# A change to a kernel

A Trainium2 kernel in Tile for eight cores. Each change is traced through the code before it is run; then its result is given, and at the end why.

## The inputs

From the reference program:

~~~python
D_MODEL = 1024
BATCH = 1
SEQ = 256
DEPTH = 2
CHUNK = 64
Q_BLOCK = 128
HEAD_DIM = 64
FOX_HEADS = 8
SB_HEADS = 8
FOX_WIDTH = FOX_HEADS * HEAD_DIM
SB_WIDTH = SB_HEADS * HEAD_DIM
BRANCH_WIDTH = FOX_WIDTH
N_BRANCHES = 2
IN_WIDTH = 3 * FOX_WIDTH + FOX_HEADS + 3 * SB_WIDTH + N_BRANCHES * D_MODEL
PEER_HEADS = 8
PEER_DK = 128
N_KEYS = 128
N_EXPERTS = N_KEYS * N_KEYS
PEER_TOPK = 16
PEER_BLOCK = 128
EPS = 1e-6
kernel_name = "hybrid_fox_stickbreak_peer_adaln"
_drawn_inputs = setup_float32
def setup_float32(seed: int = 0) -> dict:
    key = jax.random.key(0)
    ks = jax.random.split(key, 18)
    D = D_MODEL
    def nrm(k, shape, s):
        return jax.random.normal(k, shape, jnp.float32) * s
    return {
        "x": nrm(ks[0], (BATCH, SEQ, D), 1.0),
        "c": nrm(ks[1], (BATCH, D), 1.0),
        "ada_w": nrm(ks[2], (DEPTH, D, 6 * D), 0.5 * D ** -0.5),
        "ada_b": nrm(ks[3], (DEPTH, 6 * D), 0.02),
        "attn_norm": 1.0 + nrm(ks[4], (DEPTH, D), 0.02),
        "ffn_norm": 1.0 + nrm(ks[5], (DEPTH, D), 0.02),
        "w_in": nrm(ks[6], (DEPTH, D, IN_WIDTH), D ** -0.5),
        "fox_bf": jnp.linspace(1.0, 5.0, FOX_HEADS, dtype=jnp.float32)[None, :]
                  + nrm(ks[7], (DEPTH, FOX_HEADS), 0.1),
        "fox_q_gain": 1.0 + nrm(ks[8], (DEPTH, HEAD_DIM), 0.02),
        "fox_k_gain": 1.0 + nrm(ks[9], (DEPTH, HEAD_DIM), 0.02),
        "w_branch": nrm(ks[10], (DEPTH, N_BRANCHES, BRANCH_WIDTH, D), BRANCH_WIDTH ** -0.5),
        "w_out": nrm(ks[11], (DEPTH, D, D), D ** -0.5),
        "peer_wq": nrm(ks[12], (DEPTH, D, PEER_HEADS * PEER_DK), D ** -0.5),
        "peer_k1": nrm(ks[13], (DEPTH, PEER_HEADS, N_KEYS, PEER_DK // 2), (PEER_DK // 2) ** -0.5),
        "peer_k2": nrm(ks[14], (DEPTH, PEER_HEADS, N_KEYS, PEER_DK // 2), (PEER_DK // 2) ** -0.5),
        "peer_u": nrm(ks[15], (DEPTH, N_EXPERTS, D), D ** -0.5),
        "peer_v": nrm(ks[16], (DEPTH, N_EXPERTS, D), 1.0),
    }
def setup_float32(seed=0):
    import zlib
    import numpy as np
    out = dict(_drawn_inputs(seed))
    spreads = {}
    factors = {'attn_norm': 3.087, 'fox_q_gain': 5.63, 'fox_k_gain': 5.832}
    for name, (base, spread) in spreads.items():
        noise = np.random.default_rng([zlib.crc32(name.encode()), seed]).standard_normal(out[name].shape)
        drawn = base * np.exp(spread * noise) if base else spread * noise
        out[name] = __import__('jax').numpy.asarray(drawn.astype(out[name].dtype))
    for name, factor in factors.items():
        out[name] = (out[name] * factor).astype(out[name].dtype)
    return out
def setup_inputs():
    return {k: jnp.asarray(v).astype(jnp.bfloat16) for k, v in setup_float32(0).items()}
~~~

## The kernel

This version passes the check below.

~~~python
import numpy as np
import concourse.bass as bass
import concourse.tile as tile
from concourse import mybir
ACT = mybir.ActivationFunctionType
ALU = mybir.AluOpType
AX = mybir.AxisListType
F32 = mybir.dt.float32
BF16 = mybir.dt.bfloat16
F16 = mybir.dt.float16
U32 = mybir.dt.uint32
I32 = mybir.dt.int32
GROUPS = [list(range(8))]
EPS = 1e-6
NEG = -1.0e30
LOW = 400
def input_shard_spec():
    eight = ("core_a", "core_b", "hbm")
    return {
        "ada_w": (None, eight, None),
        "peer_wq": (None, None, eight),
        "peer_k1": (None, eight, None, None),
        "peer_k2": (None, eight, None, None),
        "w_branch": (None, None, None, eight),
        "w_out": (None, None, eight),
        "peer_u": (None, eight, None),
        "peer_v": (None, eight, None),
    }
def _constants():
    p = np.arange(128)
    ident = np.eye(128)
    foxmask = np.concatenate([np.zeros((128, 128)), np.where(p[None, :] > p[:, None], NEG, 0.0)], 1)
    tri = (p[:, None] <= p[None, :]).astype(np.float64)
    lneg = -(p[:, None] >= p[None, :]).astype(np.float64)
    strict = (p[:, None] < p[None, :]).astype(np.float64)
    m01 = np.concatenate([strict, np.ones((128, 128)), strict], 1)
    mneg = np.where(m01 > 0, 0.0, NEG)
    iota16 = np.tile(np.arange(16), (128, 1))
    cols = [ident, foxmask, tri, lneg, m01, mneg, iota16]
    offs, o = [], 0
    for c in cols:
        offs.append((o, c.shape[1]))
        o += c.shape[1]
    return np.concatenate(cols, 1).astype(np.float32), offs
def kernel(tc, ins, outs):
    nc = tc.nc
    out = outs[0]
    pid = nc.partition_id()
    V, S, G, T = nc.vector, nc.scalar, nc.gpsimd, nc.tensor
    from contextlib import ExitStack
    with ExitStack() as es:
        cp = es.enter_context(tc.sbuf_pool(name="const", bufs=1))
        wp = es.enter_context(tc.sbuf_pool(name="w", bufs=1))
        st = es.enter_context(tc.sbuf_pool(name="st", bufs=2))
        wk = es.enter_context(tc.sbuf_pool(name="wk", bufs=1))
        sm = es.enter_context(tc.sbuf_pool(name="sm", bufs=2))
        ps = es.enter_context(tc.psum_pool(name="ps", bufs=1))
        def pst(shape, dt, tag, bufs):
            return ps.tile(shape, dt, name=tag, tag=tag, bufs=bufs)
        xown = wk.tile([128, 2, 128], BF16, name="xown", tag="xown")
        nc.sync.dma_start(out=xown[:], in_=ins["x"][0, :, bass.ds(pid * 128, 128)].rearrange("(a p) d -> p a d", p=128))
        cnp, offs = _constants()
        ctab = nc.inline_tensor(cnp)
        cf = cp.tile([128, cnp.shape[1]], F32, name="cf")
        nc.scalar.dma_start(out=cf[:, 0:128], in_=ctab[:, 0:128])
        def csl(i):
            return cf[:, offs[i][0]:offs[i][0] + offs[i][1]]
        c_tri, c_lneg, c_m01, c_mneg = csl(2), csl(3), csl(4), csl(5)
        cbm = {i: cp.tile([128, offs[i][1]], BF16, name=f"cb{i}") for i in (0, 1, 6)}
        V.tensor_copy(cbm[0][:], csl(0))
        def cbl(i):
            return cbm[i][:]
        ident16 = cp.tile([128, 128], F16, name="ident16")
        V.tensor_copy(ident16[:], csl(0))
        ident, foxmask, iota16 = cbl(0), cbl(1), cbl(6)
        ones_f = cp.tile([128, 128], F32, name="ones_f")
        V.memset(ones_f[:], 1.0)
        negones_f = cp.tile([128, 128], F32, name="negones_f")
        V.memset(negones_f[:], -1.0)
        invd = cp.tile([128, 8], F32, name="invd")
        V.memset(invd[:], 1.0 / 1024)
        inv64 = cp.tile([64, 64], F32, name="inv64")
        V.memset(inv64[:], 1.0 / 64)
        epsc = cp.tile([128, 1], F32, name="epsc")
        V.memset(epsc[:], EPS)
        epsl = cp.tile([128, 1], F32, name="epsl")
        V.memset(epsl[:], EPS)
        def log_exp_table(after):
            S.add_instruction(mybir.InstLoadActFuncSet(name=nc.get_next_instruction_name(), act_func_set_id=6,
                                                       ins=[S.lower_ap(after)], outs=[S.lower_ap(epsl[:])]))
        log_exp_table(epsl[:])
        iotaE = cp.tile([128, 128, 16], BF16, name="iotaE")
        G.iota(iotaE[:], pattern=[[1, 128], [0, 16]], base=0, channel_multiplier=0,
               allow_small_or_imprecise_dtypes=True)
        rows = cp.tile([64, 128], BF16, name="rows")
        V.memset(rows[:], 0.0)
        rq_ = nc.scalar
        rq_.dma_start(out=rows[44:45, :], in_=ins["c"][:, bass.ds(pid * 128, 128)])
        rq_.dma_start(out=rows[0:12, :], in_=ins["ada_b"][:, :].rearrange("l (m q) -> (l m) q", q=1024)[:, bass.ds(pid * 128, 128)])
        rq_.dma_start(out=rows[12:14, :], in_=ins["attn_norm"][:, bass.ds(pid * 128, 128)])
        rq_.dma_start(out=rows[14:16, :], in_=ins["ffn_norm"][:, bass.ds(pid * 128, 128)])
        rq_.dma_start(out=rows[52:54, 0:64], in_=ins["fox_q_gain"][:, :])
        rq_.dma_start(out=rows[54:56, 0:64], in_=ins["fox_k_gain"][:, :])
        prow = pst([128, 64], BF16, "tr", 2)
        T.transpose(prow[:], rows[:], ident[0:64, 0:64])
        cols = cp.tile([128, 64], F32, name="cols")
        V.tensor_copy(cols[:], prow[:])
        cin = cols[:, 44:45]
        bft = cp.tile([128, 2], BF16, name="bft")
        nc.sync.dma_start(out=bft[:], in_=ins["fox_bf"][:, bass.ds(pid, 1)].rearrange("l o -> (l o)").partition_broadcast(128))
        def hold(dst, after):
            G.tensor_copy(dst, after[0:1, 0:1].to_broadcast([1, dst.shape[-1]]))
        def load_win(l, after=None):
            win = wp.tile([128, 8, 642], BF16, name="win", tag="win", bufs=2)
            if after is not None:
                hold(win[0:1, 0, :], after)
            src = ins["w_in"][l, :, :].rearrange("(k p) n -> p k n", p=128)
            for dst0, off, n in [(0, 0, 64), (64, 1544, 64), (128, 512, 64), (192, 2056, 64),
                                 (256, 1024, 64), (320, 2568, 64), (384, 1536, 1)]:
                nc.sync.dma_start(out=win[:, :, dst0:dst0 + n], in_=src[:, :, bass.ds(pid * n + off, n)])
            for g in range(2):
                nc.sync.dma_start(out=win[:, :, 386 + 128 * g:386 + 128 * (g + 1)],
                                  in_=src[:, :, bass.ds(pid * 128 + (3080 + 1024 * g), 128)])
            return win
        def load_rest(l, after):
            wb = wp.tile([128, 8, 128], BF16, name="wb", tag="wb", bufs=2)
            for g in range(2):
                hold(wb[64 * g:64 * g + 1, 0, 0:1], after)
                nc.sync.dma_start(out=wb[64 * g:64 * g + 64, :, :],
                                  in_=ins["w_branch"][l, g, :, :].rearrange("(h d) c -> d h c", d=64))
            wo = wp.tile([128, 8, 128], BF16, name="wo", tag="wo", bufs=2)
            hold(wo[0:1, 0, 0:1], after)
            nc.sync.dma_start(out=wo[:], in_=ins["w_out"][l, :, :].rearrange("(k p) c -> p k c", p=128))
            kk = wp.tile([128, 128], BF16, name="kk", tag="kk", bufs=2)
            hold(kk[0:1, :], after)
            nc.sync.dma_start(out=kk[:, 0:64], in_=ins["peer_k1"][l, 0, :, :])
            nc.sync.dma_start(out=kk[:, 64:128], in_=ins["peer_k2"][l, 0, :, :])
            wq = wp.tile([128, 8, 128], BF16, name="wq", tag="wq", bufs=2)
            hold(wq[0:1, 0, 0:1], after)
            nc.sync.dma_start(out=wq[:], in_=ins["peer_wq"][l, :, :].rearrange("(k p) c -> p k c", p=128))
            return wb, wo, kk, wq
        def load_u(l, after):
            uT = wp.tile([128, 8, 2048], BF16, name="uT", tag="uT")
            for c8 in range(8):
                un = st.tile([128, 2, 1024], BF16, name="un", tag="un", bufs=3)
                hold(un[0:1, 0, 0:1], after)
                nc.sync.dma_start(out=un[:], in_=ins["peer_u"][l, c8 * 256:(c8 + 1) * 256, :].rearrange("(i p) d -> p i d", p=128))
                for dk in range(0, 8, 4):
                    pt = pst([128, 4, 256], BF16, "tr", 2)
                    for d4 in range(4):
                        for i in range(2):
                            T.transpose(pt[:, d4, i * 128:(i + 1) * 128],
                                        un[:, i, (dk + d4) * 128:(dk + d4 + 1) * 128], ident)
                    dst = uT[:, dk:dk + 4, c8 * 256:(c8 + 1) * 256]
                    if dk == 0:
                        V.tensor_copy(dst, pt[:])
                    else:
                        S.copy(dst, pt[:])
            return uT
        def load_v(l, v, part, after):
            for q in (range(0, 4), range(4, 8))[part]:
                hold(v[0:1, q * 2, 0:1], after)
                nc.sync.dma_start(out=v[:, q * 2:(q + 1) * 2, :],
                                  in_=ins["peer_v"][l, q * 256:(q + 1) * 256, :].rearrange("(i p) d -> p i d", p=128))
        def allgather(dst, src):
            with tc.collective(replica_groups=GROUPS, shared_outs=[dst], sems=1) as cc:
                inc = cc.remote_dma_broadcast_einops(dst, src, remote_sem=cc.sems[0], repeat="R p f -> S p R f")
                cc.wait_inc(cc.sems[0], 16, acquire=[dst])
        def alltoall(dst, src):
            with tc.collective(replica_groups=GROUPS, shared_outs=[dst], sems=1) as cc:
                inc = cc.remote_dma_broadcast_einops(dst, src, remote_sem=cc.sems[0], rearrange="R p S f -> S p R f")
                cc.wait_inc(cc.sems[0], 16, acquire=[dst])
        ce = cp.tile([128, 1], F32, name="ce")
        V.tensor_scalar(ce[:], cin, -1.0, 80.0, op0=ALU.mult, op1=ALU.min)
        S.activation(ce[:], ce[:], ACT.Exp)
        V.tensor_scalar_add(ce[:], ce[:], 1.0)
        V.reciprocal(ce[:], ce[:])
        V.tensor_tensor(ce[:], ce[:], cin, op=ALU.mult)
        sc = cp.tile([128, 2], BF16, name="sc")
        V.tensor_copy(sc[:, 0:1], ce[:])
        V.tensor_tensor(sc[:, 1:2], ce[:], sc[:, 0:1], op=ALU.subtract)
        mine = cp.tile([128, 2, 6], F32, name="mine")
        amul = cp.tile([128, 2, 2], F32, name="amul")
        def load_ada(l, after=None):
            aws = []
            for q in range(3):
                aw = st.tile([128, 2048], BF16, name="aw", tag="un", bufs=3)
                if after is not None:
                    hold(aw[0:1, 0:1], after)
                nc.sync.dma_start(out=aw[:], in_=ins["ada_w"][l, :, q * 2048:(q + 1) * 2048])
                aws.append(aw)
            return aws
        def modulation(l, aw):
            pm = pst([128, 8, 6, 2], F32, "mm", 4)
            for m in range(6):
                for r in range(8):
                    j = m * 8 + r
                    T.matmul(pm[:, r, m, :], lhsT=aw[j // 16][:, (j % 16) * 128:(j % 16 + 1) * 128], rhs=sc[:], start=True, stop=True)
            mp = sm.tile([128, 8, 6], F32, name="mpart", tag="mpart")
            S.copy(mp[:], pm[:, :, :, 0])
            V.tensor_tensor(mp[:], mp[:], pm[:, :, :, 1], op=ALU.add)
            mr = sm.tile([128, 8, 6], F32, name="mrecv", tag="mrecv")
            alltoall(mr[:], mp[:])
            V.tensor_reduce(mine[:, l, :], mr[:].rearrange("p r m -> p m r"), axis=AX.X, op=ALU.add)
            V.tensor_tensor(mine[:, l, :], mine[:, l, :], cols[:, 6 * l:6 * l + 6], op=ALU.add)
            for w2 in range(2):
                V.scalar_tensor_tensor(amul[:, l, w2:w2 + 1], in0=mine[:, l, 3 * w2 + 1:3 * w2 + 2], scalar=1.0,
                                       in1=cols[:, 12 + 2 * w2 + l:13 + 2 * w2 + l], op0=ALU.add, op1=ALU.mult)
        aw0 = load_ada(0)
        win = load_win(0)
        nc.sync.dma_start(out=cf[:, 128:], in_=ctab[:, 128:])
        for i in (1, 6):
            V.tensor_copy(cbm[i][:], csl(i))
        modulation(0, aw0)
        pt = pst([128, 2, 128], BF16, "tr", 2)
        for a in range(2):
            T.transpose(pt[:, a, :], xown[:, a, :], ident)
        xres = wk.tile([128, 256], F32, name="xres", tag="xres", bufs=2)
        V.tensor_copy(xres[:], pt[:].rearrange("p a t -> p (a t)"))
        def split(l, name, tag, src):
            if l == 0:
                t = wk.tile([128, 2, 256], BF16, name=name, tag=tag)
                S.copy(t[:, 0, :], src)
                V.tensor_tensor(t[:, 1, :], src, t[:, 0, :], op=ALU.subtract)
            else:
                t = wk.tile([128, 1, 256], F16, name=name, tag=tag)
                V.tensor_copy(t[:, 0, :], src)
            return t
        def gather(l, name, src):
            P = 2 if l == 0 else 1
            t = wk.tile([128, 8, P, 256], BF16 if l == 0 else F16, name=name, tag="gat", bufs=2)
            allgather(t[:].rearrange("p r a f -> p r (a f)"), src[:].rearrange("p a f -> p (a f)"))
            return t
        def norm_mod(l, w2, xres):
            sq = wk.tile([128, 256], F32, name="sq", tag="r")
            V.tensor_tensor(sq[:], xres[:], xres[:], op=ALU.mult)
            pm = pst([128, 512], F32, "mm", 4)
            T.matmul(pm[0:1, 0:256], lhsT=invd[:, 0:1], rhs=sq[:], start=True, stop=True)
            part = wk.tile([1, 256], F32, name="part", tag="part")
            V.tensor_copy(part[:], pm[0:1, 0:256])
            parts = wk.tile([8, 256], F32, name="parts", tag="parts")
            with tc.collective(replica_groups=GROUPS, shared_outs=[parts[:]], sems=1) as cc:
                cc.remote_dma_broadcast_einops(parts[:], part[:], remote_sem=cc.sems[0], repeat="R p f -> S (R p) f")
                cc.wait_inc(cc.sems[0], 16, acquire=[parts[:]])
            pm2 = pst([128, 512], F32, "mm", 4)
            T.matmul(pm2[:, 0:256], lhsT=ones_f[0:8, :], rhs=parts[:], start=True, stop=True)
            r = wk.tile([128, 256], F32, name="r", tag="r")
            S.activation(r[:], pm2[:, 0:256], ACT.Ln, bias=epsl[:, 0:1])
            S.activation(r[:], r[:], ACT.Exp, scale=-0.5)
            V.tensor_tensor(r[:], xres[:], r[:], op=ALU.mult)
            V.tensor_scalar(r[:], r[:], amul[:, l, w2:w2 + 1], mine[:, l, 3 * w2:3 * w2 + 1], op0=ALU.mult, op1=ALU.add)
            return gather(l, "h", split(l, "hp", "hp", r[:]))
        for l in range(2):
            h = norm_mod(l, 0, xres)
            hflag = h[:].rearrange("p r a t -> p (r a t)")
            if l == 0:
                wb, wo, kk, wq = load_rest(0, hflag)
            with tc.high_priority(offset=-LOW):
                uT = load_u(l, hflag)
            vw = wp.tile([128, 16, 1024], BF16, name="vw", tag="vw")
            P = 2 if l == 0 else 1
            AD = F32 if l == 0 else F16
            KP = [(k, a) for k in range(8) for a in range(P)]
            pqk = pst([128, 2, 256], F32, "mm", 4)
            for j in range(2):
                for k, a in KP:
                    T.matmul(pqk[:, j, :], lhsT=win[:, k, j * 128:(j + 1) * 128], rhs=h[:, k, a, :],
                             start=(k + a == 0), stop=(k == 7 and a == P - 1))
            pv = pst([128, 2, 256], F32, "mm", 4)
            for a in range(2):
                for k, b in KP:
                    T.matmul(pv[:, a, 0:129], lhsT=h[:, k, b, a * 128:(a + 1) * 128], rhs=win[:, k, 256:385],
                             start=(k + b == 0), stop=(k == 7 and b == P - 1))
            qk = wk.tile([128, 2, 256], F32, name="qk", tag="qk")
            S.mul(qk[64:128, 0, :], pqk[64:128, 0, :], 0.125)
            V.tensor_copy(qk[64:128, 1, :], pqk[64:128, 1, :])
            sq2 = wk.tile([64, 2, 256], F32, name="sq2", tag="sq2")
            S.square(sq2[:], pqk[0:64, :, :])
            pn = pst([128, 512], F32, "mm", 4)
            T.matmul(pn[0:64, :], lhsT=inv64[:], rhs=sq2[:].rearrange("p a t -> p (a t)"), start=True, stop=True)
            rq = wk.tile([64, 2, 256], F32, name="rq", tag="sq2")
            S.activation(rq[:].rearrange("p a t -> p (a t)"), pn[0:64, :], ACT.Ln, bias=epsc[0:64, 0:1])
            S.activation(rq[:], rq[:], ACT.Exp, scale=-0.5)
            gq = sm.tile([64, 2], F32, name="gq", tag="gq")
            V.tensor_scalar_mul(gq[:, 0:1], cols[0:64, 52 + l:53 + l], 0.125)
            V.tensor_copy(gq[:, 1:2], cols[0:64, 54 + l:55 + l])
            for j in range(2):
                V.scalar_tensor_tensor(qk[0:64, j, :], in0=pqk[0:64, j, :], scalar=gq[:, j:j + 1], in1=rq[:, j, :],
                                       op0=ALU.mult, op1=ALU.mult)
            vb = wk.tile([128, 2, 128], AD, name="vb", tag="vb")
            S.copy(vb[:], pv[:, :, 0:128])
            fu = sm.tile([128, 2], F32, name="fu", tag="fu")
            V.tensor_scalar(fu[:], pv[:, :, 128], bft[:, l:l + 1], -1.0, op0=ALU.add, op1=ALU.mult)
            fe = sm.tile([128, 2], F32, name="fe", tag="fe")
            V.tensor_scalar_min(fe[:], fu[:], 40.0)
            S.activation(fe[:], fe[:], ACT.Exp)
            S.activation(fe[:], fe[:], ACT.Ln, bias=1.0)
            nf = sm.tile([128, 2], F32, name="nf", tag="nf")
            V.tensor_tensor(nf[:], fu[:], fe[:], op=ALU.max)
            nfb = wk.tile([128, 2, 128], F32, name="nfb", tag="nfb")
            for a in range(2):
                V.tensor_scalar_mul(nfb[:, a, :], ones_f[:], nf[:, a:a + 1])
            pz = pst([128, 512], F32, "big", 2)
            T.matmul(pz[:, 0:256], lhsT=qk[64:128, 1, 0:128], rhs=qk[64:128, 0, :], start=True, stop=True)
            T.matmul(pz[:, 256:384], lhsT=qk[64:128, 1, 128:256], rhs=qk[64:128, 0, 128:256], start=False, stop=True, skip_group_check=True)
            az = wk.tile([128, 384], F32, name="az_s", tag="az_s")
            V.tensor_scalar_min(az[:], pz[:, 0:384], 40.0)
            S.activation(az[:], az[:], ACT.Exp)
            S.activation(az[:], az[:], ACT.Ln, bias=1.0)
            sp = wk.tile([128, 384], F32, name="sp", tag="sp")
            V.tensor_tensor(sp[:], pz[:, 0:384], az[:], op=ALU.max)
            V.tensor_tensor(sp[:], sp[:], c_m01, op=ALU.mult)
            T.matmul(pz[:, 0:256], lhsT=c_lneg, rhs=sp[:, 0:256], start=False, stop=True, skip_group_check=True)
            T.matmul(pz[:, 128:256], lhsT=negones_f[:], rhs=sp[:, 256:384], start=False, stop=True, skip_group_check=True)
            T.matmul(pz[:, 256:384], lhsT=c_lneg, rhs=sp[:, 256:384], start=False, stop=True, skip_group_check=True)
            V.scalar_tensor_tensor(az[:], in0=pz[:, 0:384], scalar=0.0, in1=c_mneg, op0=ALU.min, op1=ALU.add)
            pTs = wk.tile([128, 384], AD, name="pTs", tag="pTs")
            S.activation(pTs[:], az[:], ACT.Exp)
            pS = pst([128, 512], F32, "big", 2)
            pS0 = pst([128, 512], F32, "mm", 4)
            T.matmul(pS0[:, 0:128], lhsT=qk[0:64, 0, 0:128], rhs=qk[0:64, 1, 0:128], start=True, stop=False)
            T.matmul(pS0[:, 0:128], lhsT=nfb[:, 0, :], rhs=c_tri, start=False, stop=False)
            T.matmul(pS0[:, 0:128], lhsT=ident, rhs=foxmask[:, 128:256], start=False, stop=True)
            T.matmul(pS[:, 128:384], lhsT=qk[0:64, 0, 128:256], rhs=qk[0:64, 1, :], start=True, stop=False)
            T.matmul(pS[:, 128:256], lhsT=nfb[:, 0, :], rhs=c_tri, start=False, stop=False, skip_group_check=True)
            T.matmul(pS[:, 256:384], lhsT=nfb[:, 0, :], rhs=ones_f[:], start=False, stop=False, skip_group_check=True)
            T.matmul(pS[:, 256:384], lhsT=nfb[:, 1, :], rhs=c_tri, start=False, stop=False, skip_group_check=True)
            T.matmul(pS[:, 128:384], lhsT=ident, rhs=foxmask, start=False, stop=True)
            pf = wk.tile([128, 384], AD, name="pf", tag="pf")
            nm = sm.tile([128, 2], F32, name="nm", tag="nm")
            ss = sm.tile([128, 2], F32, name="ss", tag="ss")
            for a, (lo, hi) in enumerate([(0, 128), (128, 384)]):
                pSa = pS if a else pS0
                V.tensor_reduce(nm[:, a:a + 1], pSa[:, lo:hi], axis=AX.X, op=ALU.max, negate=True)
                S.activation(pf[:, lo:hi], pSa[:, lo:hi], ACT.Exp, bias=nm[:, a:a + 1], accum_out=ss[:, a:a + 1])
            V.reciprocal(ss[:], ss[:])
            for a, (lo, hi) in enumerate([(0, 128), (128, 384)]):
                V.tensor_scalar_mul(pf[:, lo:hi], pf[:, lo:hi], ss[:, a:a + 1])
            ptf = pst([128, 3, 128], AD, "tr", 2)
            idt = csl(0) if l == 0 else ident16[:]
            T.transpose(ptf[:, 0, :], pf[:, 0:128], idt)
            T.transpose(ptf[:, 1, :], pf[:, 128:256], idt)
            T.transpose(ptf[:, 2, :], pf[:, 256:384], idt)
            pTf = wk.tile([128, 384], AD, name="pTf", tag="pTf")
            V.tensor_copy(pTf[:], ptf[:].rearrange("p a t -> p (a t)"))
            pyt = pst([128, 512], F32, "mm", 4)
            pyt2 = pst([128, 512], F32, "mm", 4)
            yT = wk.tile([128, 256], F32, name="yT", tag="yT")
            for g, (pp, pt) in enumerate([(pTf, pyt), (pTs, pyt2)]):
                sl = slice(64 * g, 64 * g + 64)
                T.matmul(pt[sl, 0:256], lhsT=vb[:, 0, sl], rhs=pp[:, 0:256], start=True, stop=True)
                T.matmul(pt[sl, 128:256], lhsT=vb[:, 1, sl], rhs=pp[:, 256:384], start=False, stop=True, skip_group_check=True)
                if g == 0:
                    V.tensor_copy(yT[sl, :], pt[sl, 0:256])
                else:
                    S.copy(yT[sl, :], pt[sl, 0:256])
            pg = pst([128, 2, 256], F32, "mm", 4)
            for g in range(2):
                for k, a in KP:
                    T.matmul(pg[:, g, :], lhsT=win[:, k, 386 + 128 * g:386 + 128 * (g + 1)], rhs=h[:, k, a, :],
                             start=(k + a == 0), stop=(k == 7 and a == P - 1))
            gate = wk.tile([128, 2, 256], F32, name="gate", tag="gate")
            V.tensor_scalar(gate[:], pg[:], -1.0, 40.0, op0=ALU.mult, op1=ALU.min)
            S.activation(gate[:], gate[:], ACT.Exp)
            S.activation(gate[:], gate[:], ACT.Ln, bias=1.0)
            V.scalar_tensor_tensor(gate[:], in0=pg[:], scalar=-1.0, in1=gate[:], op0=ALU.mult, op1=ALU.max)
            S.activation(gate[:], gate[:], ACT.Exp, scale=-1.0)
            yall = gather(l, "yall", split(l, "yp", "hp", yT[:]))
            pb0 = pst([128, 512], F32, "mm", 4)
            pb1 = pst([128, 512], F32, "mm", 4)
            pbs = [pb0, pb1]
            for g in range(2):
                sl = slice(64 * g, 64 * g + 64)
                for hh, a in KP:
                    T.matmul(pbs[g][:, 0:256], lhsT=wb[sl, hh, :], rhs=yall[sl, hh, a, :],
                             start=(hh + a == 0), stop=(hh == 7 and a == P - 1))
            mg = gate
            V.tensor_tensor(mg[:, 0, :], pbs[0][:, 0:256], gate[:, 0, :], op=ALU.mult)
            V.tensor_tensor(mg[:, 1, :], pbs[1][:, 0:256], gate[:, 1, :], op=ALU.mult)
            V.tensor_tensor(mg[:, 0, :], mg[:, 0, :], mg[:, 1, :], op=ALU.add)
            mall = gather(l, "mall", split(l, "mp", "hp", mg[:, 0, :]))
            po = pst([128, 512], F32, "mm", 4)
            for k, a in KP:
                T.matmul(po[:, 0:256], lhsT=wo[:, k, :], rhs=mall[:, k, a, :], start=(k + a == 0), stop=(k == 7 and a == P - 1))
            xres2 = wk.tile([128, 256], F32, name="xres", tag="xres", bufs=2)
            V.scalar_tensor_tensor(xres2[:], in0=po[:, 0:256], scalar=mine[:, l, 2:3], in1=xres[:], op0=ALU.mult, op1=ALU.add)
            xres = xres2
            h = norm_mod(l, 1, xres)
            load_v(l, vw, 0, h[:].rearrange("p r a t -> p (r a t)"))
            pk = pst([128, 4, 256], BF16, "tr", 2)
            T.transpose(pk[:, 0, 0:128], kk[:], ident)
            kT = wk.tile([128, 128], F32 if l == 0 else BF16, name="kT", tag="kT")
            S.copy(kT[:], pk[:, 0, 0:128])
            pq = pst([128, 512], F32, "mm", 4)
            for k, a in KP:
                T.matmul(pq[:, 0:256], lhsT=wq[:, k, :], rhs=h[:, k, a, :], start=(k + a == 0), stop=(k == 7 and a == P - 1))
            qT = wk.tile([128, 256], AD, name="qT", tag="qT")
            S.copy(qT[:, 0:128], pq[:, 0:128])
            V.tensor_copy(qT[:, 128:256], pq[:, 128:256])
            scs = []
            for tg in range(2):
                sc2 = wk.tile([128, 2, 128], F32, name="sc2", tag="sc2", bufs=2)
                for f in range(2):
                    psA = pst([128, 512], F32, "mm", 4)
                    sl = slice(64 * f, 64 * f + 64)
                    T.matmul(psA[:, 0:128], lhsT=qT[sl, tg * 128:(tg + 1) * 128], rhs=kT[sl, :], start=True, stop=True)
                    S.copy(sc2[:, f, :], psA[:, 0:128])
                scs.append(sc2)
            def choose(tg):
                sc2 = scs[tg]
                vv = wk.tile([128, 2, 16], F32, name="vv", tag="vv", bufs=2)
                ii = wk.tile([128, 2, 16], U32, name="ii", tag="ii", bufs=2)
                jj = wk.tile([128, 16], U32, name="jj", tag="jj", bufs=2)
                tv = wk.tile([128, 16], F32, name="tv", tag="tv", bufs=2)
                tmp = wk.tile([128, 2, 128], F32, name="tmp", tag="tmp", bufs=2)
                for f in range(2):
                    V.max(vv[:, f, 0:8], sc2[:, f, :])
                    V.match_replace(tmp[:, f, :], in_to_replace=vv[:, f, 0:8], in_values=sc2[:, f, :], imm_value=-3.0e38)
                    V.max(vv[:, f, 8:16], tmp[:, f, :])
                    V.max_index(ii[:, f, 0:8], vv[:, f, 0:8], sc2[:, f, :])
                    V.max_index(ii[:, f, 8:16], vv[:, f, 8:16], tmp[:, f, :])
                cand = wk.tile([128, 16, 16], F32, name="cand", tag="cand")
                V.tensor_tensor(cand[:], vv[:, 0, :].unsqueeze(2).to_broadcast([128, 16, 16]),
                                vv[:, 1, :].unsqueeze(1).to_broadcast([128, 16, 16]), op=ALU.add)
                cf2 = cand[:].rearrange("p a b -> p (a b)")
                cnd2 = wk.tile([128, 256], F32, name="cnd2", tag="tmp", bufs=2)
                V.max(tv[:, 0:8], cf2)
                V.match_replace(cnd2[:], in_to_replace=tv[:, 0:8], in_values=cf2, imm_value=-3.0e38)
                V.max(tv[:, 8:16], cnd2[:])
                V.max_index(jj[:, 0:8], tv[:, 0:8], cf2)
                V.max_index(jj[:, 8:16], tv[:, 8:16], cnd2[:])
                X = wk.tile([128, 3, 16], BF16, name="X", tag="X", bufs=2)
                ge = sm.tile([128, 16], F32, name="ge", tag="ge")
                gs = sm.tile([128, 2], F32, name="gs", tag="gs")
                V.tensor_scalar_mul(gs[:, 1:2], tv[:, 0:1], -1.0)
                S.activation(ge[:], tv[:], ACT.Exp, bias=gs[:, 1:2], accum_out=gs[:, 0:1])
                j12 = wk.tile([128, 2, 16], U32, name="j12", tag="j12", bufs=2)
                V.tensor_single_scalar(j12[:, 0, :], jj[:], 4, op=ALU.logical_shift_right)
                V.tensor_single_scalar(j12[:, 1, :], jj[:], 15, op=ALU.bitwise_and)
                j12f = wk.tile([128, 2, 16], BF16, name="j12f", tag="j12f", bufs=2)
                V.tensor_copy(j12f[:], j12[:])
                iif = wk.tile([128, 2, 16], BF16, name="iif", tag="iif", bufs=2)
                V.tensor_copy(iif[:], ii[:])
                oh = wk.tile([128, 2, 16, 16], BF16, name="oh", tag="oh")
                for z in range(2):
                    V.tensor_tensor(oh[:, z, :, :], j12f[:, z, :].unsqueeze(2).to_broadcast([128, 16, 16]),
                                    iota16.unsqueeze(1).to_broadcast([128, 16, 16]), op=ALU.is_equal)
                    V.tensor_tensor(oh[:, z, :, :], oh[:, z, :, :], iif[:, z, :].unsqueeze(1).to_broadcast([128, 16, 16]), op=ALU.mult)
                ef = wk.tile([128, 2, 16], F32, name="ef", tag="ef", bufs=2)
                V.tensor_reduce(ef[:], oh[:], axis=AX.X, op=ALU.add)
                V.tensor_copy(X[:, 0:2, :], ef[:])
                V.reciprocal(gs[:, 0:1], gs[:, 0:1])
                V.tensor_scalar_mul(X[:, 2, :], ge[:], gs[:, 0:1])
                pX = pst([128, 3, 128], F32, "mm", 4)
                for f in range(3):
                    T.matmul(pX[0:16, f, :], lhsT=X[:, f, :], rhs=ident, start=True, stop=True)
                xs = wk.tile([16, 8, 3, 16], BF16, name="xs", tag="xs", bufs=2)
                S.copy(xs[:].rearrange("j s f t -> j f s t"), pX[0:16, :, :].rearrange("j f (s t) -> j f s t", s=8))
                eT = wk.tile([128, 3, 16], BF16, name="eT", tag="eT", bufs=2)
                with tc.collective(replica_groups=GROUPS, shared_outs=[eT[:]], sems=1) as cc:
                    cc.remote_dma_broadcast_einops(eT[:].rearrange("p f t -> p (f t)"), xs[:].rearrange("j s f t -> j s (f t)"),
                                                   remote_sem=cc.sems[0], rearrange="R j S f -> S (R j) f")
                    cc.wait_inc(cc.sems[0], 16, acquire=[eT[:]])
                return eT
            def spread(tg, eT):
                oA = wk.tile([128, 128, 16], BF16, name="oA", tag="oA")
                oB = wk.tile([128, 128, 16], BF16, name="oB", tag="oB")
                def bc(f):
                    return eT[:, f, :].unsqueeze(1).to_broadcast([128, 128, 16])
                V.tensor_tensor(oB[:], iotaE[:], bc(1), op=ALU.is_equal)
                V.tensor_tensor(oA[:], iotaE[:], bc(0), op=ALU.is_equal)
                V.tensor_tensor(oA[:], oA[:], bc(2), op=ALU.mult)
                Gs = wk.tile([128, 128, 16], F16, name="Gs", tag="Gs")
                for t4 in range(4):
                    pG = pst([128, 4, 128], F32, "mm", 4)
                    for t in range(4):
                        T.matmul(pG[:, t, :], lhsT=oB[:, :, t4 * 4 + t], rhs=oA[:, :, t4 * 4 + t], start=True, stop=True)
                    dst = Gs[:, :, t4 * 4:t4 * 4 + 4].rearrange("p e t -> p t e")
                    if t4 % 2 == 0:
                        V.tensor_copy(dst, pG[:])
                    else:
                        S.copy(dst, pG[:])
                Gr = wk.tile([128, 8, 256], F16, name="Gr", tag="Gr", bufs=2)
                alltoall(Gr[:], Gs[:].rearrange("p (s i) t -> p s (i t)", s=8))
                return Gr
            eTs = [choose(0)]
            load_v(l, vw, 1, eTs[0][:, 0, :])
            if l == 0:
                aw1 = load_ada(1, eTs[0][:, 0, :])
            eTs.append(choose(1))
            if l == 0:
                win_next = load_win(1, eTs[1][:, 0, :])
                rest_next = load_rest(1, eTs[1][:, 0, :])
            Grs = [spread(0, eTs[0])]
            act = wk.tile([128, 2, 16, 128], BF16, name="act", tag="act")
            for i2 in range(8):
                pH = pst([128, 2, 256], F32, "big", 2)
                for d in range(2):
                    i = i2 * 2 + d
                    for k in range(8):
                        T.matmul(pH[:, d, :], lhsT=uT[:, k, i * 128:(i + 1) * 128], rhs=h[:, k, 0, :],
                                 start=(k == 0), stop=(k == 7))
                S.activation(act[:, :, 2 * i2:2 * i2 + 2, :].rearrange("p a d t -> p d a t"),
                             pH[:].rearrange("p d (a t) -> p d a t", a=2), ACT.Gelu)
            if l == 0:
                modulation(1, aw1)
                log_exp_table(act[:, 1, 15, 0:1])
            xres2 = wk.tile([128, 256], F32, name="xres", tag="xres", bufs=2)
            for tg in range(2):
                if tg == 1:
                    Grs.append(spread(1, eTs[1]))
                grv = Grs[tg][:].rearrange("p r (i t) -> p r i t", i=16)
                for q in range(4):
                    av = act[:, tg, q * 4:(q + 1) * 4, :].rearrange("p i (r t) -> p r i t", r=8)
                    V.tensor_tensor(av, av, grv[:, :, q * 4:(q + 1) * 4, :], op=ALU.mult)
                ys = wk.tile([128, 1024], BF16, name="ys", tag="ys")
                pys = []
                for dh in range(2):
                    py = pst([128, 512], F32, "big", 2)
                    pys.append(py)
                for i in range(16):
                    for dh in range(2):
                        T.matmul(pys[dh][:], lhsT=act[:, tg, i, :], rhs=vw[:, i, dh * 512:(dh + 1) * 512],
                                 start=(i == 0), stop=(i == 15))
                V.tensor_copy(ys[:, 0:512], pys[0][:])
                S.copy(ys[:, 512:1024], pys[1][:])
                yr = wk.tile([128, 8, 128], BF16, name="yr", tag="yr", bufs=2)
                alltoall(yr[:], ys[:].rearrange("p (s d) -> p s d", s=8))
                pr = pst([128, 512], F32, "mm", 4)
                for r in range(8):
                    T.matmul(pr[:, 0:128], lhsT=yr[:, r, :], rhs=ident, start=(r == 0), stop=(r == 7))
                ts_ = slice(tg * 128, (tg + 1) * 128)
                V.scalar_tensor_tensor(xres2[:, ts_], in0=pr[:, 0:128], scalar=mine[:, l, 5:6], in1=xres[:, ts_], op0=ALU.mult, op1=ALU.add)
            xres = xres2
            if l == 0:
                win = win_next
                wb, wo, kk, wq = rest_next
        xb = wk.tile([128, 256], BF16, name="xb", tag="xb")
        V.tensor_copy(xb[:], xres[:])
        pt = pst([128, 2, 128], BF16, "tr", 2)
        for a in range(2):
            T.transpose(pt[:, a, :], xb[:, a * 128:(a + 1) * 128], ident)
        xo = wk.tile([128, 256], BF16, name="xo", tag="xo")
        V.tensor_copy(xo[:], pt[:].rearrange("p a d -> p (a d)"))
        oall = wk.tile([128, 8, 256], BF16, name="oall", tag="gat", bufs=2)
        allgather(oall[:], xo[:])
        ov = oall[:].rearrange("p r (a d) -> p a r d", a=2)
        for a in range(2):
            nc.sync.dma_start(out=out[0, a * 128:(a + 1) * 128, :].rearrange("p (r d) -> p r d", r=8), in_=ov[:, a, :, :])
~~~

## The check

Each version is built for the chip and then run in the instruction-level simulator with its race detector on. The run must end, and the outputs must be finite and agree with the reference within bounds. A version can fail by a data race, a semaphore race, a deadlock, NaN or inf, wrong values, a read of memory that it has not written, or a refusal by the build. The simulator fills memory that was never written with NaN and refuses most reads of bytes that still belong to an earlier tile. Tile gives a tile its slot at its first write; tiles of one tag take their slots in the order in which the code first writes them, while other ready work may be reordered; a deadlock over slots is found when the kernel is built.

## Change 1, to the kernel above

~~~diff
--- before.py
+++ after.py
@@ -95,7 +95,8 @@
         rows = cp.tile([64, 128], BF16, name="rows")
         V.memset(rows[:], 0.0)
         rq_ = nc.scalar
-        rq_.dma_start(out=rows[44:45, :], in_=ins["c"][:, bass.ds(pid * 128, 128)])
+        ccol = cp.tile([128, 1], BF16, name="ccol")
+        rq_.dma_start(out=ccol[:], in_=ins["c"][:, bass.ds(pid * 128, 128)].rearrange("o p -> p o"))
         rq_.dma_start(out=rows[0:12, :], in_=ins["ada_b"][:, :].rearrange("l (m q) -> (l m) q", q=1024)[:, bass.ds(pid * 128, 128)])
         rq_.dma_start(out=rows[12:14, :], in_=ins["attn_norm"][:, bass.ds(pid * 128, 128)])
         rq_.dma_start(out=rows[14:16, :], in_=ins["ffn_norm"][:, bass.ds(pid * 128, 128)])
@@ -105,29 +106,31 @@
         T.transpose(prow[:], rows[:], ident[0:64, 0:64])
         cols = cp.tile([128, 64], F32, name="cols")
         V.tensor_copy(cols[:], prow[:])
-        cin = cols[:, 44:45]
+        cin = cp.tile([128, 1], F32, name="cin")
+        V.tensor_copy(cin[:], ccol[:])
         bft = cp.tile([128, 2], BF16, name="bft")
         nc.sync.dma_start(out=bft[:], in_=ins["fox_bf"][:, bass.ds(pid, 1)].rearrange("l o -> (l o)").partition_broadcast(128))
         def hold(dst, after):
             G.tensor_copy(dst, after[0:1, 0:1].to_broadcast([1, dst.shape[-1]]))
-        def load_win(l, after=None):
-            win = wp.tile([128, 8, 642], BF16, name="win", tag="win", bufs=2)
-            if after is not None:
-                hold(win[0:1, 0, :], after)
+        def load_win(l, win, part, after=None):
             src = ins["w_in"][l, :, :].rearrange("(k p) n -> p k n", p=128)
-            for dst0, off, n in [(0, 0, 64), (64, 1544, 64), (128, 512, 64), (192, 2056, 64),
-                                 (256, 1024, 64), (320, 2568, 64), (384, 1536, 1)]:
-                nc.sync.dma_start(out=win[:, :, dst0:dst0 + n], in_=src[:, :, bass.ds(pid * n + off, n)])
-            for g in range(2):
-                nc.sync.dma_start(out=win[:, :, 386 + 128 * g:386 + 128 * (g + 1)],
-                                  in_=src[:, :, bass.ds(pid * 128 + (3080 + 1024 * g), 128)])
-            return win
-        def load_rest(l, after):
+            cuts = [(0, 0, 64, 64), (64, 1544, 64, 64), (128, 512, 64, 64), (192, 2056, 64, 64),
+                    (256, 1024, 64, 64), (320, 2568, 64, 64), (384, 1536, 1, 1),
+                    (386, 3080, 128, 128), (514, 4104, 128, 128)]
+            for dst0, off, n, step in (cuts[0:4], cuts[4:])[part]:
+                if after is not None:
+                    hold(win[0:1, 0, dst0:dst0 + 1], after)
+                nc.sync.dma_start(out=win[:, :, dst0:dst0 + n], in_=src[:, :, bass.ds(pid * step + off, n)])
+        def win_tile():
+            return wp.tile([128, 8, 642], BF16, name="win", tag="win", bufs=2)
+        def load_wb(l, after):
             wb = wp.tile([128, 8, 128], BF16, name="wb", tag="wb", bufs=2)
             for g in range(2):
                 hold(wb[64 * g:64 * g + 1, 0, 0:1], after)
                 nc.sync.dma_start(out=wb[64 * g:64 * g + 64, :, :],
                                   in_=ins["w_branch"][l, g, :, :].rearrange("(h d) c -> d h c", d=64))
+            return wb
+        def load_rest(l, after):
             wo = wp.tile([128, 8, 128], BF16, name="wo", tag="wo", bufs=2)
             hold(wo[0:1, 0, 0:1], after)
             nc.sync.dma_start(out=wo[:], in_=ins["w_out"][l, :, :].rearrange("(k p) c -> p k c", p=128))
@@ -138,25 +141,32 @@
             wq = wp.tile([128, 8, 128], BF16, name="wq", tag="wq", bufs=2)
             hold(wq[0:1, 0, 0:1], after)
             nc.sync.dma_start(out=wq[:], in_=ins["peer_wq"][l, :, :].rearrange("(k p) c -> p k c", p=128))
-            return wb, wo, kk, wq
+            return wo, kk, wq
         def load_u(l, after):
-            uT = wp.tile([128, 8, 2048], BF16, name="uT", tag="uT")
-            for c8 in range(8):
-                un = st.tile([128, 2, 1024], BF16, name="un", tag="un", bufs=3)
-                hold(un[0:1, 0, 0:1], after)
-                nc.sync.dma_start(out=un[:], in_=ins["peer_u"][l, c8 * 256:(c8 + 1) * 256, :].rearrange("(i p) d -> p i d", p=128))
+            un = wp.tile([128, 16, 1024], BF16, name="un", tag="vw")
+            for q in range(8):
+                hold(un[0:1, q * 2, 0:1], after)
+                nc.sync.dma_start(out=un[:, q * 2:(q + 1) * 2, :],
+                                  in_=ins["peer_u"][l, q * 256:(q + 1) * 256, :].rearrange("(i p) d -> p i d", p=128))
+            return un
+        def turn_u(uT, un, lo, hi):
+            for c8 in range(lo, hi):
                 for dk in range(0, 8, 4):
                     pt = pst([128, 4, 256], BF16, "tr", 2)
                     for d4 in range(4):
                         for i in range(2):
                             T.transpose(pt[:, d4, i * 128:(i + 1) * 128],
-                                        un[:, i, (dk + d4) * 128:(dk + d4 + 1) * 128], ident)
+                                        un[:, c8 * 2 + i, (dk + d4) * 128:(dk + d4 + 1) * 128], ident)
                     dst = uT[:, dk:dk + 4, c8 * 256:(c8 + 1) * 256]
                     if dk == 0:
                         V.tensor_copy(dst, pt[:])
                     else:
                         S.copy(dst, pt[:])
-            return uT
+        def warm(src, n):
+            pw = pst([128, 512], F32, "mm", 4)
+            w = src.shape[-1]
+            for _ in range(n):
+                T.matmul(pw[:, 0:w], lhsT=ident, rhs=src, start=True, stop=True)
         def load_v(l, v, part, after):
             for q in (range(0, 4), range(4, 8))[part]:
                 hold(v[0:1, q * 2, 0:1], after)
@@ -171,11 +181,11 @@
                 inc = cc.remote_dma_broadcast_einops(dst, src, remote_sem=cc.sems[0], rearrange="R p S f -> S p R f")
                 cc.wait_inc(cc.sems[0], 16, acquire=[dst])
         ce = cp.tile([128, 1], F32, name="ce")
-        V.tensor_scalar(ce[:], cin, -1.0, 80.0, op0=ALU.mult, op1=ALU.min)
+        V.tensor_scalar(ce[:], cin[:], -1.0, 80.0, op0=ALU.mult, op1=ALU.min)
         S.activation(ce[:], ce[:], ACT.Exp)
         V.tensor_scalar_add(ce[:], ce[:], 1.0)
         V.reciprocal(ce[:], ce[:])
-        V.tensor_tensor(ce[:], ce[:], cin, op=ALU.mult)
+        V.tensor_tensor(ce[:], ce[:], cin[:], op=ALU.mult)
         sc = cp.tile([128, 2], BF16, name="sc")
         V.tensor_copy(sc[:, 0:1], ce[:])
         V.tensor_tensor(sc[:, 1:2], ce[:], sc[:, 0:1], op=ALU.subtract)
@@ -184,7 +194,7 @@
         def load_ada(l, after=None):
             aws = []
             for q in range(3):
-                aw = st.tile([128, 2048], BF16, name="aw", tag="un", bufs=3)
+                aw = st.tile([128, 2048], BF16, name="aw", tag="aw", bufs=3)
                 if after is not None:
                     hold(aw[0:1, 0:1], after)
                 nc.sync.dma_start(out=aw[:], in_=ins["ada_w"][l, :, q * 2048:(q + 1) * 2048])
@@ -207,10 +217,8 @@
                 V.scalar_tensor_tensor(amul[:, l, w2:w2 + 1], in0=mine[:, l, 3 * w2 + 1:3 * w2 + 2], scalar=1.0,
                                        in1=cols[:, 12 + 2 * w2 + l:13 + 2 * w2 + l], op0=ALU.add, op1=ALU.mult)
         aw0 = load_ada(0)
-        win = load_win(0)
-        nc.sync.dma_start(out=cf[:, 128:], in_=ctab[:, 128:])
-        for i in (1, 6):
-            V.tensor_copy(cbm[i][:], csl(i))
+        win = win_tile()
+        load_win(0, win, 0)
         modulation(0, aw0)
         pt = pst([128, 2, 128], BF16, "tr", 2)
         for a in range(2):
@@ -226,12 +234,16 @@
                 t = wk.tile([128, 1, 256], F16, name=name, tag=tag)
                 V.tensor_copy(t[:, 0, :], src)
             return t
-        def gather(l, name, src):
+        def gather(l, name, src, fill=None):
             P = 2 if l == 0 else 1
             t = wk.tile([128, 8, P, 256], BF16 if l == 0 else F16, name=name, tag="gat", bufs=2)
             allgather(t[:].rearrange("p r a f -> p r (a f)"), src[:].rearrange("p a f -> p (a f)"))
+            if fill is None:
+                warm(src[:, 0, :], 10)
+            else:
+                fill()
             return t
-        def norm_mod(l, w2, xres):
+        def norm_mod(l, w2, xres, fill1=None, fill2=None, sent=None):
             sq = wk.tile([128, 256], F32, name="sq", tag="r")
             V.tensor_tensor(sq[:], xres[:], xres[:], op=ALU.mult)
             pm = pst([128, 512], F32, "mm", 4)
@@ -242,6 +254,10 @@
             with tc.collective(replica_groups=GROUPS, shared_outs=[parts[:]], sems=1) as cc:
                 cc.remote_dma_broadcast_einops(parts[:], part[:], remote_sem=cc.sems[0], repeat="R p f -> S (R p) f")
                 cc.wait_inc(cc.sems[0], 16, acquire=[parts[:]])
+            if fill1 is None:
+                warm(sq[:, 0:64].bitcast(BF16), 20)
+            else:
+                fill1()
             pm2 = pst([128, 512], F32, "mm", 4)
             T.matmul(pm2[:, 0:256], lhsT=ones_f[0:8, :], rhs=parts[:], start=True, stop=True)
             r = wk.tile([128, 256], F32, name="r", tag="r")
@@ -249,15 +265,26 @@
             S.activation(r[:], r[:], ACT.Exp, scale=-0.5)
             V.tensor_tensor(r[:], xres[:], r[:], op=ALU.mult)
             V.tensor_scalar(r[:], r[:], amul[:, l, w2:w2 + 1], mine[:, l, 3 * w2:3 * w2 + 1], op0=ALU.mult, op1=ALU.add)
-            return gather(l, "h", split(l, "hp", "hp", r[:]))
+            hp = split(l, "hp", "hp", r[:])
+            if sent is not None:
+                sent(hp[:, 0, :])
+            return gather(l, "h", hp, fill2)
         for l in range(2):
-            h = norm_mod(l, 0, xres)
+            if l == 0:
+                def sent0(hp):
+                    load_win(0, win, 1, hp)
+                h = norm_mod(0, 0, xres, sent=sent0)
+            else:
+                h = norm_mod(1, 0, xres)
             hflag = h[:].rearrange("p r a t -> p (r a t)")
             if l == 0:
-                wb, wo, kk, wq = load_rest(0, hflag)
-            with tc.high_priority(offset=-LOW):
-                uT = load_u(l, hflag)
-            vw = wp.tile([128, 16, 1024], BF16, name="vw", tag="vw")
+                hold(cf[0:1, 128:129], hflag)
+                nc.sync.dma_start(out=cf[:, 128:], in_=ctab[:, 128:])
+                for i in (1, 6):
+                    V.tensor_copy(cbm[i][:], csl(i))
+            wb = load_wb(l, hflag)
+            un = load_u(l, hflag)
+            uT = wp.tile([128, 8, 2048], BF16, name="uT", tag="uT")
             P = 2 if l == 0 else 1
             AD = F32 if l == 0 else F16
             KP = [(k, a) for k in range(8) for a in range(P)]
@@ -365,7 +392,8 @@
             S.activation(gate[:], gate[:], ACT.Ln, bias=1.0)
             V.scalar_tensor_tensor(gate[:], in0=pg[:], scalar=-1.0, in1=gate[:], op0=ALU.mult, op1=ALU.max)
             S.activation(gate[:], gate[:], ACT.Exp, scale=-1.0)
-            yall = gather(l, "yall", split(l, "yp", "hp", yT[:]))
+            yall = gather(l, "yall", split(l, "yp", "hp", yT[:]), lambda: turn_u(uT, un, 0, 3))
+            wo, kk, wq = load_rest(l, yall[:].rearrange("p r a t -> p (r a t)"))
             pb0 = pst([128, 512], F32, "mm", 4)
             pb1 = pst([128, 512], F32, "mm", 4)
             pbs = [pb0, pb1]
@@ -378,14 +406,15 @@
             V.tensor_tensor(mg[:, 0, :], pbs[0][:, 0:256], gate[:, 0, :], op=ALU.mult)
             V.tensor_tensor(mg[:, 1, :], pbs[1][:, 0:256], gate[:, 1, :], op=ALU.mult)
             V.tensor_tensor(mg[:, 0, :], mg[:, 0, :], mg[:, 1, :], op=ALU.add)
-            mall = gather(l, "mall", split(l, "mp", "hp", mg[:, 0, :]))
+            mall = gather(l, "mall", split(l, "mp", "hp", mg[:, 0, :]), lambda: turn_u(uT, un, 3, 5))
             po = pst([128, 512], F32, "mm", 4)
             for k, a in KP:
                 T.matmul(po[:, 0:256], lhsT=wo[:, k, :], rhs=mall[:, k, a, :], start=(k + a == 0), stop=(k == 7 and a == P - 1))
             xres2 = wk.tile([128, 256], F32, name="xres", tag="xres", bufs=2)
             V.scalar_tensor_tensor(xres2[:], in0=po[:, 0:256], scalar=mine[:, l, 2:3], in1=xres[:], op0=ALU.mult, op1=ALU.add)
             xres = xres2
-            h = norm_mod(l, 1, xres)
+            h = norm_mod(l, 1, xres, lambda: turn_u(uT, un, 5, 7), lambda: turn_u(uT, un, 7, 8))
+            vw = wp.tile([128, 16, 1024], BF16, name="vw", tag="vw")
             load_v(l, vw, 0, h[:].rearrange("p r a t -> p (r a t)"))
             pk = pst([128, 4, 256], BF16, "tr", 2)
             T.transpose(pk[:, 0, 0:128], kk[:], ident)
@@ -488,9 +517,6 @@
             if l == 0:
                 aw1 = load_ada(1, eTs[0][:, 0, :])
             eTs.append(choose(1))
-            if l == 0:
-                win_next = load_win(1, eTs[1][:, 0, :])
-                rest_next = load_rest(1, eTs[1][:, 0, :])
             Grs = [spread(0, eTs[0])]
             act = wk.tile([128, 2, 16, 128], BF16, name="act", tag="act")
             for i2 in range(8):
@@ -502,13 +528,15 @@
                                  start=(k == 0), stop=(k == 7))
                 S.activation(act[:, :, 2 * i2:2 * i2 + 2, :].rearrange("p a d t -> p d a t"),
                              pH[:].rearrange("p d (a t) -> p d a t", a=2), ACT.Gelu)
+            Grs.append(spread(1, eTs[1]))
             if l == 0:
                 modulation(1, aw1)
+                win_next = win_tile()
+                for part in range(2):
+                    load_win(1, win_next, part, Grs[1][:, 0, :])
                 log_exp_table(act[:, 1, 15, 0:1])
             xres2 = wk.tile([128, 256], F32, name="xres", tag="xres", bufs=2)
             for tg in range(2):
-                if tg == 1:
-                    Grs.append(spread(1, eTs[1]))
                 grv = Grs[tg][:].rearrange("p r (i t) -> p r i t", i=16)
                 for q in range(4):
                     av = act[:, tg, q * 4:(q + 1) * 4, :].rearrange("p i (r t) -> p r i t", r=8)
@@ -534,7 +562,6 @@
             xres = xres2
             if l == 0:
                 win = win_next
-                wb, wo, kk, wq = rest_next
         xb = wk.tile([128, 256], BF16, name="xb", tag="xb")
         V.tensor_copy(xb[:], xres[:])
         pt = pst([128, 2, 128], BF16, "tr", 2)
~~~

### Trace

1. Hunks in order, no judgement.
 - `ccol`/`cin`: `c` is loaded by a transposing access pattern into [128,1] BF16, then copied to F32. Row 44 of `rows` keeps its memset zeros.
 - `load_win` is split into two parts with per-cut holds; `win_tile()` uses tag "win", bufs 2. `load_wb` is cut out of `load_rest`.
 - `load_u` fills `un` [128,16,1024] under tag "vw" (one slot). `turn_u` transposes it into `uT` through PSUM tag "tr".
 - `warm` is new: matmuls into a PSUM tile `pw`, tag "mm" (4).
 - `aw` gets its own tag, bufs 3.
 - The `cf[:, 128:]` load and the casts of `cbm` 1 and 6 move after the first `h`.
 - `gather` and `norm_mod` gain fills and `sent`.
 - `load_rest` moves after `yall` and `vw` after the second `h`; `spread(1)` moves before `modulation(1, aw1)`.

2. `ccol`: the source is [1,128] viewed as [128,1], so 128 two-byte runs. The descriptor count is tiny against the 65,535 per engine in the Trainium skill's DMA page. `V.tensor_copy(cin[:], ccol[:])` follows the load, and `cin[:]` is used at both sites. `rows` is fully written by its memset, so the transpose reads defined bytes. Closed.

3. `load_win`: part 0 writes columns 0–255; part 1 writes 256–384, 386–513 and 514–641. The second gate's offset is 3080+1024 = 4104, as listed. Column 385 stays unwritten, but the reads are `256:385`, `386:514` and `514:642`. Is part 1 present before `pv`? `sent(hp[:, 0, :])` runs inside `norm_mod(0, 0, ...)`, ahead of the projections. In layer 1 both parts are loaded under hold `Grs[1][:, 0, :]`, and `win_next` takes the second slot. Nothing is missing.

4. Constants: `hold(cf[0:1, 128:129], hflag)`, then the DMA into `cf[:, 128:]`, then the two casts. First uses of the moved slices are `c_m01`, `c_lneg`, `c_mneg`, `c_tri`, `foxmask` and later `iota16`, all after that point in the loop. Before it only `ident` and `csl(0)` are read, both from columns 0–127, loaded early. Closed.

5. Slot "vw", one buffer: first writes come in the order un0, vw0, un1, vw1. The last reads of un0 are in `turn_u(uT, un, 7, 8)`, inside `norm_mod(l, 1, ...)`, before `load_v(l, vw, 0, ...)`. vw0's last reads are the second tg's matmuls, before layer 1's `load_u`. No tile waits on a later one, so no cycle. `turn_u` ranges are 0–3, 3–5, 5–7, 7–8: all eight c8 values, and index c8*2+i reaches 15. `uT` is complete before the `pH` matmuls. Space: tag "un" (3 × 4096 bytes) becomes "aw" (3 × 4096 bytes), and the new `un` lies inside the existing "vw" slot; growth is two tiny tiles.

6. `spread(1)` early: Gr has two slots, both live until the tg loop; `oA`, `oB` and `Gs` are single and are reused after spread(0)'s readers. Every core writes the collectives in the same order: Gr1, then layer 1's modulation. `Grs` has length 2 when indexed by tg. `load_wb` and `load_rest` each get two slots and are called before `wb`, `wo`, `kk` and `wq` are read. Closed.

7. `warm` in PSUM: could "mm" slots lock up? In `norm_mod` the order is `pm`, `pw`, `pm2`; `pm` is released by the copy to `part`, and `pw` has only its matmuls. At most a few are live, so four slots suffice. Output width is 128 or 256 fp32, inside a bank. In layer 1 `src[:, 0, :]` is F16 against BF16 `ident`; the layer-1 line `lhsT=win[...], rhs=h[...]` pairs the same dtypes.

8. `warm` operand: `warm(sq[:, 0:64].bitcast(BF16), 20)`. Each fp32 square becomes two bf16 numbers, the upper half an ordinary value and the lower half the low 16 mantissa bits. Can a lower half be NaN or inf? A bf16 is so when bits 14–7 are all ones.

 Layer 0, first call: `xres` is a transpose of bf16 x, with 8-bit significands. The square has 15 or 16 significant bits, so at most 15 fraction bits at positions 22–8 of the fp32 word. Bit 7 is always 0, so the exponent field never reaches 255. The exponent of a lower half is at most 254, which is finite. The identity product adds only zeros to it and stays finite. This call is clean.

9. Second use: `norm_mod(l, 1, xres, lambda: ...)` supplies `fill1`, so `warm` is skipped in both layers.

 Third use: `h = norm_mod(1, 0, xres)` supplies no fill. Here `xres` is `xres2`, the result of `V.scalar_tensor_tensor(xres2[:, ts_], in0=pr..., scalar=mine..., in1=xres...)`, a general fp32 number. Its square is rounded to 24 bits, and the low 16 bits are practically arbitrary. Eight given bits are all ones with chance about 1/256. The slice holds 128 × 64 = 8192 squares per core, so about 32 lower halves per core are inf or NaN. The chance of none is about e^-32.

10. What such an operand does: the Trainium skill's TensorE page says a matmul computes `lhsT.T @ rhs`, so an output column sums over all 128 partitions. With `lhsT=ident`, an inf in one row is multiplied by the 0s of the other outputs, and 0 × inf is NaN. Entire columns of `pw` become NaN.

 Does `pw` reach an output? No line reads it. The slot is reused by `pm2` or a later tile, whose first matmul has `start=True` and overwrites the columns it writes, so final values would stay right. The check, however, may also refuse a NaN or inf that arises on the way, and these lie in the operand and result of an executed instruction. The clamps at 40 and 80 before some of the Exps, and masks of -1e30 and -3.0e38 instead of infinity, fit code that stays finite at every instruction.

11. `warm` in `gather`: `src[:, 0, :]` is the plain `hp` value, in BF16 or F16, without reinterpretation and finite. The fp32 tile `sq` shares tag "r" with `r`, bufs 1; `r` is first written after the warm matmuls in program order and waits for their reads, so no overlap arises.

12. Weighing: loads, slot order, collectives and constants all close. The one fault found is the reinterpreted `sq` at the start of layer 1, certain in its data on any schedule; layer 0 passes the same line only because bf16 squares leave bit 7 clear. The remaining doubt is whether a never-read PSUM tile is checked; if it is not, the version would pass. The forecast is a non-finite value met in the warm matmuls of `norm_mod(1, 0, xres)`.

Verdict before the run: it produces NaN or inf (chance of passing: 17 in 100).

### Result

The version produced NaN or inf.

~~~text
concourse.bass_interp.WorkerFailure: Worker process crashed during simulation: 1 (exit code 1), 2 (exit code 1), 3 (exit code 1), 4 (exit code 1), 5 (exit code 1), 6 (exit code 1), 8 (exit code 1)
Worker 1 raised bass_rust.NonfiniteError: sq_1383 has 26 nan elements, 0.15869140625%
(The other workers' errors are in this exception's `raised`, and on stderr.)
~~~

## Trying a fix

Steps 8 and 9 found it: the view `sq[:, 0:64].bitcast(BF16)` holds 128 × 128 = 16384 elements, and 26 of them are Worker 1's 0.15869140625%, near the predicted 32. `sq_1383` is likely layer 1's tile. The warm operand must be a value conversion.

~~~diff
--- before.py
+++ after.py
@@ -256,5 +256,7 @@
                 cc.wait_inc(cc.sems[0], 16, acquire=[parts[:]])
             if fill1 is None:
-                warm(sq[:, 0:64].bitcast(BF16), 20)
+                sqb = wk.tile([128, 128], BF16, name="sqb", tag="xb")
+                V.tensor_copy(sqb[:], sq[:, 0:128])
+                warm(sqb[:], 20)
             else:
                 fill1()
~~~

The copy rounds finite squares to finite bf16 values, so all 20 matmuls keep their width and their dependence on `sq` with no stray bit patterns. `sqb` needs 256 bytes in the existing 512-byte `xb` slot, so space does not grow; its two uses end before the final `xb`, so no slot cycle forms. The other warm operand is finite already. The rest of layer 1, which the crash hid, is the main doubt. Chance of passing: 86 in 100.

The patched version passed the check.

The run confirms that the warm-up matmuls pass the check with `sqb`, and that layer 1 hid no second fault; the patched version was not run on a chip. The patch cures the operand and keeps all 20 matmuls, at the price of one Vector copy before them. "The warm operand must be a value conversion" is too strong: a BF16 tile loaded from the inputs, such as `win`, is finite without one. The `warm` in `gather` reinterprets nothing and needs no mending.

## Why change 1 failed

The rule is bit layout, read from the code: `bitcast` reinterprets bytes, and a BF16 number whose bits 14 to 7 are all ones is inf or NaN. Before the change no line viewed an F32 tile as BF16, so no BF16 operand held the raw low bits of an F32 number.

The values that reach the outputs would not change on a chip, and only the check objects: no line reads `pw`, and the next tile in its bank starts with a `start=True` matmul that overwrites the columns later read.

The trace in hindsight. Steps 8 and 9 decided it and hold: the low halves are harmless in layer 0 and partly non-finite in layer 1.

One clause of step 12 is false, that the version would pass if a never-read PSUM tile is not checked: the message names the operand `sq_1383`, and the operand alone stops the run. Whether the simulator would also object to `pw` alone was not run. Step 10's inference that the check covers values on the way is borne out for an operand. The trace named no second fault, and the patched version showed none.

To carry over. When an instruction reads a reinterpreted F32 tile as BF16, work out which bits become the exponent of the low halves, for every call and not only the first, since squares of BF16 values can hide what squares of general F32 values show.
